# A change to a kernel

A Trainium2 kernel in raw Bass. Each change is traced through the code before it is run; then its result is given, and at the end why.

## The inputs

From the reference program:

~~~python
D_MODEL = 1024
BATCH = 1
SEQ = 512
DEPTH = 2
CHUNK = 64
N_A_LAYERS = DEPTH // 2
N_B_LAYERS = DEPTH - N_A_LAYERS
A_HEADS = 8
A_DQK = D_MODEL // 16
A_DV = D_MODEL // 8
A_QK = A_HEADS * A_DQK
A_V = A_HEADS * A_DV
A_IN = 2 * A_QK + 2 * A_V + 2 * A_HEADS
B_HEADS = 16
B_DH = D_MODEL // B_HEADS
B_DIM = B_HEADS * B_DH
LEFT_CHUNKS = 8
BAND = (LEFT_CHUNKS + 1) * CHUNK
MAX_REL = 256
N_REL = 2 * MAX_REL + 1
D_FF = -(-8 * D_MODEL // (3 * 256)) * 256
EPS = 1e-6
NEG_INIT = -1e30
DEPTH_2 = 1
HEAD_DIM = 64
DA_HEADS = 4
DA_QK = DA_HEADS * 2 * HEAD_DIM
DA_V = DA_HEADS * 2 * HEAD_DIM
NA_HEADS = 8
NA_W = NA_HEADS * HEAD_DIM
GRID_W = 64
NA_ROWS = 8
NA_COLS = 16
Q_BLOCK = 128
D_FF_2 = int(math.ceil(8 * D_MODEL / 3 / 256) * 256)
IN_COLS = 2 * DA_QK + DA_V + 3 * NA_W + 2 * D_MODEL
NEG = -1e30
_drawn_inputs = setup_inputs
def setup_inputs(seed=0):
    out = dict(first_inputs(seed))
    for name, value in second_inputs(seed + 1).items():
        if name != "x":
            out[name + "_2"] = value
    return out
def setup_inputs(seed=0):
    import zlib
    import numpy as np
    out = dict(_drawn_inputs(seed))
    spreads = {}
    factors = {'b_rel_bias': 3.807,
     'kv_norm_g': 3.245,
     'lambda_q1_2': 8.0,
     'subln_w_2': 3.631,
     'rpb_2': 4.007,
     'post_mix_w_2': 3.373,
     'pre_ffn_w_2': 3.435,
     'post_ffn_w_2': 4.84}
    for name, (base, spread) in spreads.items():
        noise = np.random.default_rng([zlib.crc32(name.encode()), seed]).standard_normal(out[name].shape)
        drawn = base * np.exp(spread * noise) if base else spread * noise
        out[name] = __import__('jax').numpy.asarray(drawn.astype(out[name].dtype))
    for name, factor in factors.items():
        out[name] = (out[name] * factor).astype(out[name].dtype)
    return out
~~~

## The kernel

This version passes the check below. Parts that the changes do not touch are left out, as marked.

~~~python
import math
from contextlib import ExitStack
import concourse.bass as bass
from concourse import mybir
F32 = mybir.dt.float32
F32R = mybir.dt.float32r
ACT = mybir.ActivationFunctionType
ALU = mybir.AluOpType
P = 128
S = 512
D = 1024
DT = D // P
TT = S // P
# ... lines 14 to 20 left out
HALVES = (12, 10)
DA_HEADS = 4
# ... lines 23 to 28 left out
SLOT = 8 * 256
# ... lines 30 to 40 left out
    st = {}
    def add(name, kind, blocks, kt=DT, squares=False):
        st[name] = Stage(name, kind, blocks, kt)
        st[name].squares = squares
# ... lines 45 to 77 left out
        x.b0, x.h0, x.r0, x.s0 = b, h, r, s
# ... lines 79 to 84 left out
        x.next = y
    return st
PIECES = (((4, 4, 4), (4, 4, 4)), ((4, 4, 2), (2, 4, 4)))
def weights_of(stage, i=0):
    if stage.kind == "rows":
        return PIECES[int(stage.name[5])][i // 3][i % 3] * 512
    return stage.kt * {"down": P, "residual": 512}.get(stage.kind, 256)
class Stream:
    def __init__(self, st, names, rate, own=False):
# ... lines 94 to 110 left out
        return next((s for s, e in enumerate(self.ended) if b in e), -1)
# ... lines 112 to 122 left out
C_STEPS, DA_STEPS = 4 * (DA_HEADS + NA_HEADS // 2), 4 * DA_HEADS
# ... lines 124 to 133 left out
def build(nc, x, a_w_in, a_b_gate, a_g_head, a_w_out, b_w_q, b_rel_bias, b_w_o, kv_norm_g, w_kv,
# ... lines 135 to 137 left out
    st = plan()
# ... lines 139 to 142 left out
    with ExitStack() as ctx:
        def sem(name):
            return ctx.enter_context(nc.semaphore(name))
        def sb(name, shape, dt=F32):
# ... lines 147 to 152 stand in the diff
        rowmax = sb("rowmax", [P, P])
        rowsum = sb("rowsum", [P, P])
        rowinv = sb("rowinv", [P, P])
        lam = sb("lam", [P, 8])
        rst = sb("rst", [P, TT, 8])
        xsq = sb("xsq", [P, TT])
        eps = sb("eps", [P, 2])
        stage = sb("stage", [P, 2, SLOT])
        wh = sb("wh", [P, 2, SLOT], F32R)
        wl = sb("wl", [P, 2, SLOT], F32R)
        res = sb("res", [P, DT, S])
        xh = sb("xh", [P, DT, S], F32R)
        xl = sb("xl", [P, DT, S], F32R)
        KB = 1024
        region_base = nc.sbuf_base
        sb("region", [P, 104 * KB // 4])
        def at(name, kb, shape, dt=F32):
            return nc.alloc_sbuf_tensor_at(name, shape, dt, offset=region_base + int(kb * KB))
# ... lines 171 to 173 left out
        acc = at("acc", 48, [P, TT, D])
# ... lines 175 to 177 left out
        gainb = at("gainb", 88, [P, D])
# ... lines 179 to 226 left out
        relb = at("relb", 40, [P, 2, 2, S])
        yh = at("yh", 0, [P, DT, S], F32R)
        yl = at("yl", 16, [P, DT, S], F32R)
# ... lines 230 to 235 stand in the diff
        yah = at("yah", 88, [P, 4, S], F32R)
        yal = at("yal", 96, [P, 4, S], F32R)
# ... lines 238 to 250 left out
        psum = ctx.enter_context(nc.psum_tensor("psum", [P, 8, S], F32))
        ext_dram = nc.dram_tensor("ext_scratch", [B_HEADS, EXT], F32, kind="Internal").ap()
        rp_dram = nc.dram_tensor("rp_scratch", [16, 5, NA_HEADS * 15, 16], F32, kind="Internal").ap()
        w_loaded = [sem("w_loaded0"), sem("w_loaded1")]
        w_hi, w_lo = sem("w_hi"), sem("w_lo")
        mm_done = sem("mm_done")
        half_done, half_out = sem("half_done"), sem("half_out")
        block_out = sem("block_out")
        n_hi, n_lo = sem("n_hi"), sem("n_lo")
        norm_sum = sem("norm_sum")
        norm_root, norm_rs, ss_zero = sem("norm_root"), sem("norm_rs"), sem("ss_zero")
        sq_src, tile_sq, ss_added = sem("sq_src"), sem("tile_sq"), sem("ss_added")
        tile_sq2, ss2_added, fin_step, fin_root, fin_res = (
            sem(n) for n in ("tile_sq2", "ss2_added", "fin_step", "fin_root", "fin_res"))
        rst_t, rst_ready, h_in = sem("rst_t"), sem("rst_ready"), sem("h_in")
        h_sig, h_act, h_full, h_hi, h_lo = sem("h_sig"), sem("h_act"), sem("h_full"), sem("h_hi"), sem("h_lo")
        m_in, m_sig, m_a, m_sum, m_hi, m_lo = (sem(n) for n in ("m_in", "m_sig", "m_a", "m_sum", "m_hi", "m_lo"))
        x_in = [sem(f"x_in{t}") for t in range(TT)]
        gain0_in, gain0_t, gain0_out = sem("gain0_in"), sem("gain0_t"), sem("gain0_out")
        gain_in, small_in, gate_in = sem("gain_in"), sem("small_in"), sem("gate_in")
        q0_in, q0_hi, q0_lo = sem("q0_in"), sem("q0_hi"), sem("q0_lo")
        x_sq, x_sq3, x_root, x_diag, x_rs = sem("x_sq"), sem("x_sq3"), sem("x_root"), sem("x_diag"), sem("x_rs")
        tab_in, tab_step, tab_out = sem("tab_in"), sem("tab_step"), sem("tab_out")
        relb_in, relb_ready = [sem("relb_in0"), sem("relb_in1")], sem("relb_ready")
        q_hi, q_lo = sem("q_hi"), sem("q_lo")
# ... lines 276 to 281 stand in the diff
        wg_hi, wg_lo, g_done, g_step, g_act = sem("wg_hi"), sem("wg_lo"), sem("g_done"), sem("g_step"), sem("g_act")
        gf_in, u_t, u_ready = sem("gf_in"), sem("u_t"), sem("u_ready")
        lam_step, lam_exp, lam_mm = sem("lam_step"), sem("lam_exp"), sem("lam_mm")
        o_step, o_ready = sem("o_step"), sem("o_ready")
        a_gm, a_s, a_d, a_mask, a_p = (sem(n) for n in ("a_gm", "a_s", "a_d", "a_mask", "a_p"))
        a_pv, a_abs, a_max, a_r, a_hs, a_sq, a_ss, a_ln, a_t, a_f, a_y, a_yt, a_hi, a_lo = (
            sem(n) for n in ("a_pv", "a_abs", "a_max", "a_r", "a_hs", "a_sq", "a_ss", "a_ln", "a_t", "a_f",
                             "a_y", "a_yt", "a_hi", "a_lo"))
        s_done, s_biased, s_exp, s_inv, s_prob = (sem(n) for n in ("s_done", "s_biased", "s_exp", "s_inv", "s_prob"))
        t_done, t_out, pv_done, y_hi, y_lo = (sem(n) for n in ("t_done", "t_out", "pv_done", "y_hi", "y_lo"))
        d_sq, d_ss, d_ln, d_rs, d_full, absd_ready, absd_scaled = (
            sem(n) for n in ("d_sq", "d_ss", "d_ln", "d_rs", "d_full", "absd_ready", "absd_scaled"))
        cs_done, cs_sq, cs_add, pm_sum, pm_root, pm_rs = (
            sem(n) for n in ("cs_done", "cs_sq", "cs_add", "pm_sum", "pm_root", "pm_rs"))
        xp_scaled, xp_res, xp_hi, xp_lo, xp_sq, xp_add, xp_zero, xp_sum, xp_root, xp_rs = (
            sem(n) for n in ("xp_scaled", "xp_res", "xp_hi", "xp_lo", "xp_sq", "xp_add", "xp_zero", "xp_sum",
                             "xp_root", "xp_rs"))
        rt_done, rt_out, row_done, row_in, row_sq, row_g, row_bias, row_ln, row_rs, ot_out, stored, gainb_in = (
            sem(n) for n in ("rt_done", "rt_out", "row_done", "row_in", "row_sq", "row_g", "row_bias", "row_ln",
                             "row_rs", "ot_out", "stored", "gainb_in"))
        EVENT = {"A_outB": 0, "down01": 1, "B_outB": 2, "down11": 3}
        SPLIT = {"x": (0, xh, xl, MIX0), "A_outB": (1, x2h, x2l, FFN0), "down01": (2, xh, xl, KVN),
                 "B_outB": (3, x2h, x2l, FFN1), "down11": (4, xh, xl, FINPRE)}
# ... lines 305 to 307 left out
        c_stream = Stream(st, c_names, C_RATE)
        def natural(tile):
            return tile.rearrange("p (r b c) -> p b r c", r=NA_ROWS, b=NCB)
# ... lines 311 to 316 stand in the diff
        OUT_W = [(wh[:, 0], wl[:, 0]), (w1h, w1l), (wh[:, 1], wl[:, 1]), (w3h, w3l)]
        OUT_ORDER = (0, 1, 2, 3, 0, 2, 1, 3)
        def part_bank(name, i):
# ... lines 320 to 334 left out
        def _(sp):
            def sources(name, i):
# ... lines 337 to 339 left out
                if s.kind == "up":
# ... lines 341 to 343 left out
                    c = HALVES[0] * P * int(name[3])
# ... lines 345 to 371 left out
            def load(s, name, j, par):
                b = s.b0 + 2 * j + par if s.blocks > 1 else s.b0
                if not isinstance(b, int) or b >= 2:
                    sp.wait_ge(w_lo, b - 1)
                if s.kind == "merge":
                    c = (b - s.b0) * P
                    for w, r, k in ((w_in[0][:, 4096:5120], 0, DT), (w_branch_a[0], DT, 4), (w_branch_b[0], DT + 4, 4)):
                        dst = stage[:, par, r * P:(r + k) * P].rearrange("p (k n) -> p k n", k=k)
                        sp.dma_start(dst, w[:, bass.ds(c, P)].rearrange("(k p) n -> p k n", p=P)
                                     ).then_inc(w_loaded[par], 16)
# ... lines 382 to 384 left out
                for a in range(2):
                    sp.dma_start(dst[:, a], src[a]).then_inc(w_loaded[par], 16)
# ... lines 387 to 478 left out
            sp.dma_start(out_t[:, TT - 1, S:D], result[:, TT - 1, S:D]).then_inc(stored, 16)
            sp.wait_ge(stored, 16 * (TT + 1))
        @block.gpsimd
        def _(pool):
            nc.gpsimd.memset(ones[:, :], 1.0).then_inc(const, 1)
# ... lines 484 to 486 left out
            nc.gpsimd.memset(eps[:, 0:1], D * EPS).then_inc(const, 1)
            nc.gpsimd.memset(eps[:, 1:2], A_DV * EPS).then_inc(const, 1)
            pool.wait_ge(const, 6)
            nc.gpsimd.affine_select(out=ident[:, :], in_=ones[:, :], compare_op=ALU.is_equal, fill=0.0,
# ... lines 491 to 508 left out
            pool.wait_ge(a_mask, A_HEADS * TT)
            for p in range(B_HEADS // 2):
# ... lines 511 to 522 stand in the diff
        @block.scalar
        def _(act):
            def split(pair, b, par, n, merges=0):
                act.wait_ge(w_loaded[par], (pair + 1) * 32 + merges * 16)
                if not isinstance(b, int) or b >= 2:
                    act.wait_ge(mm_done, b - 1)
                nc.scalar.copy(wh[:, par, 0:n], stage[:, par, 0:n]).then_inc(w_hi, 1)
# ... lines 530 to 533 left out
            def outputs(name, b, i, par):
# ... lines 535 to 537 left out
                for a in range(2 if two else 1):
# ... lines 539 to 542 left out
                    if not isinstance(used, int) or used > 0:
                        act.wait_ge(ss_added, used)
                    if name == "down11" and (not isinstance(t, int) or t >= 2):
# ... lines 546 to 548 left out
                    if name == "down01":
# ... lines 550 to 552 left out
                    if name == "down11":
                        nc.scalar.activation(work[:, 2 + par:3 + par, :], tile, ACT.Square,
                                             scale=gains[:, bass.ds(t + FINAL, 1)]).then_inc(tile_sq2, 1)
            def epilogue(name, b, i, par):
                s = st[name]
                if s.kind == "up":
# ... lines 559 to 562 left out
                    nc.scalar.copy(hidh[:, bass.ds(i, 1), :], work[:, 2 + par:3 + par, :]).then_inc(h_hi, 1)
                elif s.squares:
                    outputs(name, b, i, par)
            def merge_epilogue(j, par):
# ... lines 567 to 572 left out
                nc.scalar.copy(mgh[:, bass.ds(j, 1), :], work[:, 2 * par + 1:2 * par + 2, :]).then_inc(m_hi, 1)
            def merges_before(s, j):
                if s.kind == "merge":
                    return j + 1
                return st["C_merge"].blocks // 2 if s.b0 > st["C_merge"].b0 else 0
            def linear(name, norm=None, begun=False, between=None):
# ... lines 579 to 585 stand in the diff
                def finish(j, par):
                    if s.kind == "merge":
                        merge_epilogue(2 * j + par, par)
# ... lines 589 to 599 left out
                    step(1, 1)
                    between(1)
                run_pairs(nc.scalar, s, step, 2 if between else 1)
# ... lines 603 to 608 stand in the diff
            def split_half(name, j):
                b = st[name].b0 + j
                act.wait_ge(w_loaded[j], (b // 2 + 1) * 32)
                act.wait_ge(mm_done, st[name].b0 - 2)
                nc.scalar.copy(out_hi[name][:, j, :], stage[:, j, 0:1024]).then_inc(w_hi, 1)
            def out_and_up(name, up, root_of):
                o, u = st[name], st[up]
                def split_up(j):
                    act.wait_ge(w_loaded[j], (u.b0 // 2 + 1) * 32)
                    act.wait_ge(mm_done, o.b0 - 1 + j)
                    nc.scalar.copy(wh[:, j, 0:SLOT], stage[:, j, 0:SLOT]).then_inc(w_hi, 1)
# ... lines 620 to 630 left out
                split(u.b0 // 2 + 1, u.b0 + 2, 0, SLOT)
                epilogue(up, u.b0, 0, 0)
            def split_of(b):
# ... lines 634 to 637 left out
                split(b // 2, b, b % 2, weights_of(s), merges_before(s, (b - s.b0) // 2))
# ... lines 639 to 656 left out
            def attention_a():
                split_of(1)
                act.wait_ge(gain_t, 1)
                nc.scalar.copy(gains[:, DT:NGAIN], psum[:, 6, DT:NGAIN]).then_inc(gain_out, 1)
                act.wait_ge(lam_step, 2)
                nc.scalar.activation(lam[0:1, 2:4], lam[0:1, 0:2], ACT.Exp).then_inc(lam_exp, 1)
                act.wait_ge(g_step, 2)
                act.dma_start(gf[:, :], gi[A_HEADS:2 * A_HEADS, :]).then_inc(gf_in, 16)
                split_of(2)
# ... lines 666 to 671 stand in the diff
                nc.scalar.activation(lf[:, :], lf[:, :], ACT.Ln, bias=1.0).then_inc(g_act, 1)
                split_of(3)
                act.wait_ge(g_step, 9)
                nc.scalar.copy(gmx[:, :], gm[:, :]).then_inc(g_act, 1)
                act.wait_ge(u_t, 1)
                turned = psum[:, 6, 0:2 * TT * A_HEADS].rearrange("p (w t h) -> p w t h", w=2, t=TT)
                nc.scalar.copy(ut[:, :, :], turned[:, 0]).then_inc(u_ready, 1)
# ... lines 679 to 723 left out
            def attention_b():
# ... lines 725 to 732 left out
                for s in range(B_STEPS + 2):
# ... lines 734 to 742 left out
                    if 0 <= u < B_STEPS:
                        p, qt = divmod(u, TT)
# ... lines 745 to 811 left out
            def mixer_out():
# ... lines 813 to 850 left out
                def split_ahead(b):
                    act.wait_ge(w_loaded[b % 2], ((up20 + b) // 2 + 1) * 32 + merges * 16)
                    act.wait_ge(mm_done, cout + b + 1)
                    nc.scalar.copy(wh[:, b % 2, 0:SLOT], stage[:, b % 2, 0:SLOT]).then_inc(w_hi, 1)
# ... lines 855 to 877 left out
            def rows_of_rs(n):
                act.wait_ge(rst_t, n)
                nc.scalar.copy(rst[:, :, :], psum[:, TURN_BANK[n], 0:TT * 8].rearrange("p (t h) -> p t h", t=TT)).then_inc(rst_ready, 1)
            def attention_c():
# ... lines 882 to 892 left out
                for s in range(C_STEPS + 2):
# ... lines 894 to 901 left out
                    head = n - 1
                    if 0 <= head < DA_HEADS and part == 2:
                        act.wait_ge(d_ss, head + 1)
                        nc.scalar.activation(ss[:, :], psum[:, 6, :], ACT.Ln, bias=eps[:, 1:2]).then_inc(d_ln, 1)
                        act.wait_ge(d_ln, head + 1)
                        nc.scalar.activation(ss[:, :], ss[:, :], ACT.Exp, scale=-0.5).then_inc(d_rs, 1)
                    if 0 <= head < DA_HEADS and part == 3:
                        act.wait_ge(d_full, head + 1)
                        nc.scalar.copy(yah[:, head, :], yaw[:, head, :]).then_inc(y_hi, 1)
                    u = s - 1
                    if 0 <= u < C_STEPS:
                        qt = u % TT
                        if qt == 0 and u:
                            act.wait_ge(pv_done, C_HEAD0 + u // TT)
                        for a in range(1 if u < DA_STEPS else 2):
                            act.wait_ge(t_done, c_turns(u) + a + 1)
                            k0, k1 = key_tiles(u)
                            nc.scalar.copy(bpt[:, a, k0:k1, qt * P:(qt + 1) * P],
                                           psum[:, 6, 0:width(u)].rearrange("p (k q) -> p k q", q=P)).then_inc(t_out, 1)
                    if part == 1 and head >= 0:
# ... lines 922 to 927 stand in the diff
                    for b in c_stream.splits(s):
                        split_of(b)
                nc.scalar.preload_act_table(ACT.Sigmoid)
# ... lines 931 to 948 left out
            def tile_copy(t):
                act.wait_ge(xt_done, t + 1)
                nc.scalar.copy(res[:, t, :], psum[:, 2 + t % 5, :]).then_inc(xt_out, 1)
            act.wait_ge(gain0_t, 1)
            nc.scalar.activation(gains[:, 0:DT], psum[:, 7, 0:DT], ACT.Identity, scale=math.sqrt(D)).then_inc(gain0_out, 1)
# ... lines 954 to 958 left out
            nc.scalar.copy(wh[:, 0, 0:512], stage[:, 0, 0:512]).then_inc(q0_hi, 1)
# ... lines 960 to 962 left out
            nc.scalar.copy(wgh[:, :, :], wg[:, :, :]).then_inc(wg_hi, 1)
            act.wait_ge(w_loaded[0], 32)
            nc.scalar.copy(wh[:, 0, 512:SLOT], stage[:, 0, 512:SLOT]).then_inc(w_hi, 1)
# ... lines 966 to 981 left out
        def _(dve):
            vec = nc.vector
            def split(b, par, n):
                dve.wait_ge(w_hi, b + 1)
                vec.tensor_tensor(wl[:, par, 0:n], stage[:, par, 0:n], wh[:, par, 0:n].bitcast(F32),
                                  ALU.subtract).then_inc(w_lo, 1)
            def add_square(event, t, buf):
# ... lines 989 to 992 left out
                vec.tensor_tensor(ss[:, :], ss[:, :], work[:, buf, :], ALU.add).then_inc(ss_added, 1)
# ... lines 994 to 1080 left out
            def merge_epilogue(b, j, par):
# ... lines 1082 to 1092 left out
                vec.tensor_tensor(mgl[:, bass.ds(j, 1), :], total.unsqueeze(1),
                                  mgh[:, bass.ds(j, 1), :].bitcast(F32), ALU.subtract).then_inc(m_lo, 1)
            def split_out(b):
                dve.wait_ge(w_hi, cout + b + 1)
                hi, lo = OUT_W[b]
                vec.tensor_tensor(lo[:, 0:SLOT], stage[:, b % 2, 0:SLOT], hi[:, 0:SLOT].bitcast(F32),
                                  ALU.subtract).then_inc(w_lo, 1)
            def mixer_out():
# ... lines 1101 to 1150 left out
                split(up20, 0, SLOT)
                halves(5)
                tiles(0, 4, 7)
                split(up20 + 1, 1, SLOT)
# ... lines 1155 to 1159 left out
                split(up20 + 2, 0, SLOT)
                vec.memset(ss[:, :], 0.0).then_inc(ss_zero, 1)
                dve.wait_ge(xp_rs, 2)
                epilogue("up20", up20, 0, 0)
# ... lines 1164 to 1170 stand in the diff
                def finish(j, par):
                    b = s.b0 + 2 * j + par
                    if s.kind == "merge":
# ... lines 1174 to 1180 left out
                    step(0, 0)
                    step(0, 1)
                run_pairs(vec, s, step, 1)
# ... lines 1184 to 1189 stand in the diff
            def split_half(name, j):
                dve.wait_ge(w_hi, st[name].b0 + j + 1)
                vec.tensor_tensor(out_lo[name][:, j, :], stage[:, j, 0:1024], out_hi[name][:, j, :].bitcast(F32),
                                  ALU.subtract).then_inc(w_lo, 1)
            def out_and_up(name, up, norm_of):
                o, u = st[name], st[up]
                split(u.b0, 0, SLOT)
                for i in range(4):
                    if i == 1:
                        split(u.b0 + 1, 1, SLOT)
# ... lines 1200 to 1202 left out
                    else:
                        dve.wait_ge(mm_done, o.b0 + i // 2 + 1)
# ... lines 1205 to 1208 left out
                split(u.b0 + 2, 0, SLOT)
                epilogue(up, u.b0, 0, 0)
            def split_of(b):
# ... lines 1212 to 1215 left out
                split(b, b % 2, weights_of(s))
# ... lines 1217 to 1219 left out
            def gate_finish(b):
# ... lines 1221 to 1223 left out
                vec.scalar_tensor_tensor(out=z, in0=z, scalar=0.0, in1=otmp[:, :, :].rearrange("p t n -> p (t n)"),
                                         op0=ALU.min, op1=ALU.subtract).then_inc(o_ready, 1)
            def attention_a():
# ... lines 1227 to 1241 left out
                vec.tensor_scalar(gains[:, DT:GHEAD], gains[:, DT:GHEAD], math.sqrt(D), None, ALU.mult).then_inc(gain_ready, 1)
# ... lines 1243 to 1250 left out
                vec.tensor_tensor(lam[0:1, 4:5], lam[0:1, 3:4], lam[0:1, 2:3], ALU.subtract).then_inc(lam_step, 1)
# ... lines 1252 to 1333 left out
            def attention_b():
# ... lines 1335 to 1340 left out
                for s in range(B_STEPS + 3):
                    p, qt = divmod(s, TT)
# ... lines 1343 to 1354 left out
                    if qt == 2 and p >= 1:
                        dve.wait_ge(y_hi, p)
                        vec.tensor_tensor(yl[:, p - 1, :], psum[:, 7, :], yh[:, p - 1, :].bitcast(F32),
                                          ALU.subtract).then_inc(y_lo, 1)
# ... lines 1359 to 1371 left out
            def norm_scale(k):
                dve.wait_ge(norm_root, k)
                vec.reciprocal(rs[:, :], rs[:, :]).then_inc(norm_rs, 1)
                if k != 4:
                    vec.memset(ss[:, :], 0.0).then_inc(ss_zero, 1)
# ... lines 1377 to 1393 left out
            def rows(name):
                s, half = st[name], int(name[5])
                def row_ready(c, t):
                    if t < TT - 1:
                        dve.wait_ge(row_done, 3 * (2 * half + c) + t + 1)
# ... lines 1399 to 1404 stand in the diff
                        vec.scalar_tensor_tensor(out=result[:, t, c], in0=acc[:, t, c], scalar=rowrs[:, 1, t:t + 1],
                                                 in1=result[:, t, c], op0=ALU.mult, op1=ALU.add).then_inc(ot_out, 1)
                for i in range(s.blocks):
                    b = s.b0 + i + 1
                    if i + 1 < s.blocks:
                        split(b, b % 2, weights_of(s, i + 1))
                    elif s.next:
                        split(b, b % 2, weights_of(s.next))
                    if half == 1 and i == 4:
                        dve.wait_ge(row_sq, TT)
                        vec.tensor_scalar(rowrs[:, 0, :], rowsq[:, 0, :], 1.0 / D, EPS, ALU.mult, ALU.add
# ... lines 1416 to 1420 left out
                    for t in range(TT):
                        piece, ps = acc[:, t, c * S:(c + 1) * S], psum[:, bank + t, :]
                        row_ready(c, t)
                        if half == 0:
                            last = vec.tensor_copy(piece, ps)
                        else:
                            if t == 0:
                                dve.wait_ge(block_out, st["down20"].b0 + 6)
                            last = vec.tensor_tensor(piece, piece, ps, ALU.add).then_inc(row_in, 1)
# ... lines 1430 to 1452 left out
            def attention_c():
# ... lines 1454 to 1464 left out
                for s in range(C_STEPS + 3):
                    n, qt = divmod(s, TT)
                    head = n - 1
                    if s < C_STEPS:
                        if s < DA_STEPS:
                            dve.wait_ge(absd_scaled, n + 1)
                        elif qt == 0:
                            dve.wait_ge(rpt_in[n % 2], 256 * ((n - DA_HEADS) // 2 + 1))
# ... lines 1473 to 1491 left out
                    if qt == 3 and 0 <= head < DA_HEADS:
                        dve.wait_ge(d_rs, head + 1)
# ... lines 1494 to 1496 left out
                    if qt == 0 and 1 <= head <= DA_HEADS:
                        dve.wait_ge(y_hi, C_HEAD0 + head)
                        vec.tensor_tensor(yal[:, head - 1, :], yaw[:, head - 1, :],
                                          yah[:, head - 1, :].bitcast(F32), ALU.subtract).then_inc(y_lo, 1)
                    if qt == 2 and head >= DA_HEADS:
                        dve.wait_ge(y_hi, C_HEAD0 + head + 1)
                        vec.tensor_tensor(natural(ybl[:, head - DA_HEADS, :]), by_block(psum[:, 7, :], True),
                                          natural(ybh[:, head - DA_HEADS, :].bitcast(F32)),
                                          ALU.subtract).then_inc(y_lo, 1)
# ... lines 1506 to 1510 left out
                    if s == DA_STEPS + 2:
                        dve.wait_ge(pv_done, C_HEAD0 + DA_HEADS)
                        vec.memset(bpt[:, :, 1, 3 * P:4 * P], 0.0).then_inc(pt_zero, 1)
                    if s < C_STEPS:
# ... lines 1515 to 1525 left out
                                                     in1=rows[0], op0=ALU.mult, op1=ALU.add).then_inc(s_prob, 1)
                        else:
# ... lines 1528 to 1533 stand in the diff
            def squares_of(t):
                dve.wait_ge(x_in[t], 16)
# ... lines 1536 to 1544 left out
            vec.tensor_tensor(wl[:, 0, 0:512], stage[:, 0, 0:512], wh[:, 0, 0:512].bitcast(F32),
                              ALU.subtract).then_inc(q0_lo, 1)
            tile_lo(1)
            dve.wait_ge(wg_hi, 1)
            vec.tensor_tensor(wgl[:, :, :], wg[:, :, :], wgh[:, :, :].bitcast(F32), ALU.subtract).then_inc(wg_lo, 1)
            dve.wait_ge(w_hi, 1)
            vec.tensor_tensor(wl[:, 0, 512:SLOT], stage[:, 0, 512:SLOT], wh[:, 0, 512:SLOT].bitcast(F32),
                              ALU.subtract).then_inc(w_lo, 1)
# ... lines 1553 to 1579 left out
        def _(pe):
            mm = nc.tensor.matmul
# ... lines 1582 to 1607 left out
            def out_of(b):
                if isinstance(b, int) and 0 <= b - st["up21"].b0 < 2:
                    return st["down20"].b0 + 3
                return b - 1
            def multiply(name, b, par, first, bank=None):
                s = st[name]
                pe.wait_ge(w_lo, b + 1)
                if bank is None:
                    bank = 2 * par
                    if not isinstance(b, int) or b >= 2:
                        pe.wait_ge(block_out, out_of(b))
                if first:
                    sem_, count = ready(name)
# ... lines 1621 to 1626 stand in the diff
                        for k in range(kt):
                            if first and t == 0:
                                pe.wait_ge(sem_, count + k + 1)
                            last = three(o, inh[:, k, t * P:(t + 1) * P], inl[:, k, t * P:(t + 1) * P],
                                         whp[:, k * 256:(k + 1) * 256], wlp[:, k * 256:(k + 1) * 256],
                                         k == 0, k == kt - 1)
                elif s.kind == "down":
                    for k in range(kt):
                        if first:
                            pe.wait_ge(sem_, count + k + 1)
                        last = three(psum[:, 2 * par, :], whp[:, k * P:(k + 1) * P], wlp[:, k * P:(k + 1) * P],
                                     inh[:, k, :], inl[:, k, :], k == 0, k == kt - 1)
                else:
                    order = [(a, k) for k in range(kt) for a in range(2)] if first else [
                        (a, k) for a in range(2) for k in range(kt)]
                    for a, k in order:
# ... lines 1643 to 1645 left out
                        last = three(psum[:, 2 * par + a, :], whp[:, c:c + P], wlp[:, c:c + P],
                                     inh[:, k, :], inl[:, k, :], k == 0, k == kt - 1)
                last.then_inc(mm_done, 1)
            def unit(s, i, u):
                b = s.b0 + i
                par = b % 2
                if u == 0:
                    pe.wait_ge(w_lo, b + 1)
                    pe.wait_ge(block_out, b - 1)
                inh, inl = inputs(s.name)
                whp, wlp = wh[:, par], wl[:, par]
# ... lines 1657 to 1670 left out
                if u == s.units - 1:
                    last.then_inc(mm_done, 1)
# ... lines 1673 to 1675 left out
            def attention_a():
                for k in range(DT):
# ... lines 1678 to 1682 left out
                    if k == 2:
                        pe.wait_ge(w_lo, 1)
# ... lines 1685 to 1688 left out
                    if k == DT - 1:
                        last.then_inc(mm_done, 1)
# ... lines 1691 to 1768 left out
            def attention_b():
# ... lines 1770 to 1775 left out
                for s in range(B_STEPS + 2):
                    p, qt = divmod(s, TT)
# ... lines 1778 to 1811 left out
            def attention_c():
# ... lines 1813 to 1819 left out
                for s in range(C_STEPS + 2):
                    n, qt = divmod(s, TT)
                    head = n - 1
                    if s < C_STEPS:
                        if qt == 0 and n % 2 == 0:
# ... lines 1825 to 1829 left out
                        for a in range(2):
                            rows = slice(DH * a, DH * a + DH)
                            mm(psum[:, 4 + a, 0:width(s)], t[rows, n % 4, qt * P:(qt + 1) * P],
                               t[rows, 4 + n % 4, k0 * P:k1 * P], start=True, stop=True).then_inc(s_done, 1)
                    if head >= 0 and qt == 1:
                        pe.wait_ge(t_out, c_turns(TT * n))
                        pe.wait_ge(y_lo, C_HEAD0 + head)
                        if head < DA_HEADS:
                            pe.wait_ge(block_out, st[f"C_va{head // 2}"].b0 + 1)
                        else:
                            pe.wait_ge(v_in, 512 * ((head - DA_HEADS) // 2 + 1))
                        if head < DA_HEADS:
                            for k in range(TT):
                                last = mm(psum[:, 7, :], cva[:, k, head * P:(head + 1) * P], bpt[:, 0, k, :],
                                          start=(k == 0), stop=(k == TT - 1))
                        else:
                            if head == DA_HEADS:
                                pe.wait_ge(pt_zero, 1)
                            for k, q0, q1 in ((1, 0, 4), (2, 1, 4), (0, 0, 2), (3, 2, 4)):
                                for a in range(2):
                                    c = (head - DA_HEADS) * P + DH * a
                                    last = mm(psum[DH * a:DH * a + DH, 7, q0 * P:q1 * P], cvb[:, k, c:c + DH],
# ... lines 1852 to 1860 stand in the diff
                    if summing:
                        units_of(c_stream, s, 1, 3)
                    for a in range(2):
                        if 0 <= u < C_STEPS and (a == 0 or u >= DA_STEPS):
# ... lines 1865 to 1867 left out
                            if a == 0 and summing:
                                pe.wait_ge(d_ln, head + 1)
# ... lines 1870 to 1881 left out
            def merge(b, par, first=False):
                pe.wait_ge(w_lo, b + 1)
                pe.wait_ge(block_out, b - 1)
                k = 0
                for bank, inh, inl, kt in ((0, xh, xl, DT), (1, yah, yal, 4), (2, ybh, ybl, 4)):
                    if first and bank == 2:
                        pe.wait_ge(block_out, b)
                        pe.wait_ge(y_lo, C_HEAD0 + DA_HEADS + NA_HEADS // 2)
# ... lines 1890 to 1893 left out
                last.then_inc(mm_done, 1)
            def out_and_up(name, up, norm):
# ... lines 1896 to 1900 left out
                def quarter(i):
                    j = i // 2
                    if i % 2 == 0:
                        pe.wait_ge(w_lo, o.b0 + j + 1)
# ... lines 1905 to 1915 left out
                    last.then_inc(mm_done if i % 2 else half_done, 1)
                def pair(m, b):
                    if m == 0:
                        pe.wait_ge(w_lo, u.b0 + b + 1)
# ... lines 1920 to 1926 left out
                    if m == 3:
                        last.then_inc(mm_done, 1)
# ... lines 1929 to 1957 left out
            def norm_total(k):
# ... lines 1959 to 1962 left out
                mm(psum[:, 4, :], ones[:, :], ss[:, :], start=True, stop=True).then_inc(norm_sum, 1)
            def mixer_out():
# ... lines 1965 to 1973 left out
                def half_up(b, h, a, ks=range(DT)):
                    for k in ks:
                        if b == 0 and (h == 1 or a == 0):
                            pe.wait_ge(xp_lo, 8 * h + k + 1)
                        c = (a * DT + k) * P
                        last = three(psum[:, 2 * b + a, HALF[h]], wh[:, b, c:c + P], wl[:, b, c:c + P],
                                     xh[:, k, HALF[h]], xl[:, k, HALF[h]], k == 0, k == DT - 1)
                    return last
                for h in range(8):
                    if h < 4:
                        pe.wait_ge(w_lo, cout + h + 1)
# ... lines 1985 to 2000 left out
                    if h == 4:
                        half_product(4, 1, range(4))
                        pe.wait_ge(cs_add, 8)
                        mm(psum[:, 4, HALF[0]], ones[:, :], ss[:, HALF[0]], start=True, stop=True).then_inc(pm_sum, 1)
                    half_product(h, 1, range(4 if h == 4 else 0, DT)).then_inc(cs_done if h < 4 else mm_done, 1)
                for b in range(2):
                    pe.wait_ge(w_lo, up20 + b + 1)
# ... lines 2008 to 2019 stand in the diff
                last.then_inc(mm_done, 1)
                half_up(1, 1, 0, range(2))
                pe.wait_ge(xp_add, 16)
                mm(psum[:, 7, HALF[1]], ones[:, :], ssx[:, HALF[1]], start=True, stop=True).then_inc(xp_sum, 1)
                half_up(1, 1, 0, range(2, DT))
                half_up(1, 1, 1).then_inc(mm_done, 1)
# ... lines 2026 to 2059 left out
            def rows(name):
                s, half = st[name], int(name[5])
                sem_, count = ready(name)
                for i in range(s.blocks):
                    c, m = divmod(i, 3)
                    par, bank, k0, kn = (s.b0 + i) % 2, TT * ((half + c) % 2), sum(PIECES[half][c][:m]), PIECES[half][c][m]
                    pe.wait_ge(w_lo, s.b0 + i + 1)
# ... lines 2067 to 2071 left out
                    if m < 2:
# ... lines 2073 to 2081 left out
                        last.then_inc(mm_done, 1)
                    else:
                        if c == 0:
                            pe.wait_ge(sem_, count + s.kt)
                        for t in range(TT):
                            for kk in range(kn):
                                last = product(kk, t)
                            last.then_inc(row_done if t < TT - 1 else mm_done, 1)
# ... lines 2090 to 2147 left out
~~~

## The check

Each version is built for the chip and then run in the instruction-level simulator with its race detector on. The run must end, and the outputs must be finite and agree with the reference within bounds. A version can fail by a data race, a semaphore race, a deadlock, NaN or inf, wrong values, a read of memory that it has not written, or a refusal by the build. The simulator fills memory that was never written with NaN and refuses most reads of bytes that still belong to an earlier tile.

## Change 1, to the kernel above

~~~diff
--- before.py
+++ after.py
@@ -147,6 +147,7 @@
             return ctx.enter_context(nc.sbuf_tensor(name, shape, dt))
         ident = sb("ident", [P, P])
         ones = sb("ones", [P, P])
+        ones_r = sb("ones_r", [P, P], F32R)
         gains = sb("gains", [P, NGAIN + DT])
         ss = sb("ss", [P, S])
         rs = sb("rs", [P, S])
@@ -230,6 +231,10 @@
         cva = at("cva", 16, [P, TT, 512])
         qkb = at("qkb", 24, [P, DT, S])
         cvn = at("cvn", 82, [P, TT, 256])
+        ssh = at("ssh", 86, [P, S], F32R)
+        ssl = at("ssl", 62, [P, S], F32R)
+        ownh = at("ownh", 50, [P, HALVES[1] * P], F32R)
+        ownl = at("ownl", 55, [P, HALVES[1] * P], F32R)
         cvb = at("cvb", 40, [P, TT, 512])
         absd = at("absd", 56, [P, 896])
         rpt = at("rpt", 72, [P, 2, 2, 5, P])
@@ -276,6 +281,7 @@
         rpt_in = [sem("rpt_in0"), sem("rpt_in1")]
         rp_out = sem("rp_out")
         v_in, pt_zero = sem("v_in"), sem("pt_zero")
+        ones_ready, d_hi, d_lo = sem("ones_ready"), sem("d_hi"), sem("d_lo")
         const = sem("const")
         gain_t, gain_out, gain_ready = sem("gain_t"), sem("gain_out"), sem("gain_ready")
         xt_done, xt_out = sem("xt_done"), sem("xt_out")
@@ -311,6 +317,7 @@
         def by_block(tile, turned=False):
             v = tile.rearrange("p (b r c) -> p b r c", r=NA_ROWS, b=NCB)
             return v[:, :, ::-1, ::-1] if turned else v
+        OWN = ("down01", "down11")
         TURN_BANK = {1: 6, 2: 4}
         HALF = [slice(0, S // 2), slice(S // 2, S)]
         cout, up20 = st["C_out"].b0, st["up20"].b0
@@ -511,12 +518,12 @@
                 pool.wait_ge(relb_in[p % 2], 16 * (p // 2 + 1))
                 nc.gpsimd.memset(relb[0:CHUNK, p % 2, :, 0:CHUNK], UP * NEG).then_inc(relb_ready, 1)
             pool.wait_ge(relb_ready, B_HEADS // 2)
-            pool.wait_ge(mm_done, st["down11"].b0)
+            pool.wait_ge(mm_done, st["down11"].b0 + 2)
             nc.gpsimd.iota(absd[:, :], pattern=[[2, 896]], base=-768, channel_multiplier=-2,
                            allow_small_or_imprecise_dtypes=True).then_inc(absd_ready, 1)
             pool.wait_ge(gainb_in, 16)
             for c in range(2):
-                for t in range(TT):
+                for t in range(TT - c):
                     piece = acc[:, t, c * S:(c + 1) * S]
                     pool.wait_ge(row_sq, TT * c + t + 1)
                     nc.gpsimd.tensor_tensor(piece, piece, gainb[:, c * S:(c + 1) * S], ALU.mult).then_inc(row_g, 1)
@@ -579,7 +586,8 @@
                 s = st[name]
                 def step(j, par):
                     b = s.b0 + 2 * j + par
-                    split(s.b0 // 2 + j + par, b + 1, 1 - par, weights_of(s), merges_before(s, j + par))
+                    if not (name in OWN and isinstance(j, int) and j == par == 0):
+                        split(s.b0 // 2 + j + par, b + 1, 1 - par, weights_of(s), merges_before(s, j + par))
                     if norm and isinstance(j, int) and j == par == 0:
                         norm()
                     finish(j, par)
@@ -603,6 +611,9 @@
                 step(last, 0)
                 if s.next:
                     split(s.next.b0 // 2, s.next.b0, 0, weights_of(s.next), merges_before(s.next, 0))
+                if s.next and s.next.name in OWN:
+                    act.wait_ge(w_loaded[1], (s.next.b0 // 2 + 1) * 32)
+                    nc.scalar.copy(ownh[:, :], stage[:, 1, 0:HALVES[1] * P]).then_inc(w_hi, 1)
                 if name == "C_merge":
                     split_out(1)
                 finish(last, 1)
@@ -666,6 +677,7 @@
                 nc.scalar.preload_act_table_set(LN_EXP)
                 act.wait_ge(const, 9)
                 nc.scalar.copy(selr[:, :, :], sel[:, :, :]).then_inc(g_act, 1)
+                nc.scalar.copy(ones_r[:, :], ones[:, :]).then_inc(ones_ready, 1)
                 act.wait_ge(g_step, 3)
                 nc.scalar.activation(lf[:, :], lf[:, :], ACT.Exp, scale=-1.0).then_inc(g_act, 1)
                 act.wait_ge(g_act, 2)
@@ -922,6 +934,8 @@
                         act.wait_ge(pv_done, C_HEAD0 + head + 1)
                         if head < DA_HEADS:
                             nc.scalar.activation(ss[:, :], psum[:, 7, :], ACT.Square).then_inc(d_sq, 1)
+                            act.wait_ge(d_sq, head + 1)
+                            nc.scalar.copy(ssh[:, :], ss[:, :]).then_inc(d_hi, 1)
                         else:
                             nc.scalar.copy(natural(ybh[:, head - DA_HEADS, :]),
                                            by_block(psum[:, 7, :], True)).then_inc(y_hi, 1)
@@ -1164,7 +1178,8 @@
             def linear(name, norm=None, begun=False):
                 s = st[name]
                 def step(j, par):
-                    split(s.b0 + 2 * j + par + 1, 1 - par, weights_of(s))
+                    if not (name in OWN and isinstance(j, int) and j == par == 0):
+                        split(s.b0 + 2 * j + par + 1, 1 - par, weights_of(s))
                     if norm and isinstance(j, int) and j == par == 0:
                         norm()
                     finish(j, par)
@@ -1184,6 +1199,10 @@
                 step(last, 0)
                 if s.next:
                     split(s.next.b0, 0, weights_of(s.next))
+                if s.next and s.next.name in OWN:
+                    dve.wait_ge(w_hi, s.next.b0 + 2)
+                    vec.tensor_tensor(ownl[:, :], stage[:, 1, 0:HALVES[1] * P], ownh[:, :].bitcast(F32), ALU.subtract
+                                      ).then_inc(w_lo, 1)
                 if name == "C_merge":
                     split_out(1)
                 finish(last, 1)
@@ -1399,6 +1418,11 @@
                     else:
                         dve.wait_ge(mm_done, s.b0 + 3 * c + 3)
                 def to_output(t):
+                    if t == TT - 1:
+                        piece = acc[:, t, S:D]
+                        dve.wait_ge(row_sq, TT + t + 1)
+                        dve.wait_ge(row_g, TT + t)
+                        vec.tensor_tensor(piece, piece, gainb[:, S:D], ALU.mult).then_inc(row_g, 1)
                     dve.wait_ge(row_rs, t + 1)
                     dve.wait_ge(row_g, TT + t + 1)
                     for c in (slice(0, S), slice(S, D)) if t == TT - 1 else (slice(0, D),):
@@ -1528,6 +1552,9 @@
                             for a in range(2):
                                 vec.tensor_scalar(rows[a], rows[a], rowinv[:, g + a:g + a + 1], None,
                                                   ALU.mult).then_inc(s_prob, 1)
+                    if qt == 1 and 0 <= head < DA_HEADS:
+                        dve.wait_ge(d_hi, head + 1)
+                        vec.tensor_tensor(ssl[:, :], ss[:, :], ssh[:, :].bitcast(F32), ALU.subtract).then_inc(d_lo, 1)
                 vec.memset(ss[:, :], 0.0).then_inc(ss_zero, 1)
                 linear("C_merge")
             vec.memset(ss[:, :], 0.0).then_inc(ss_zero, 1)
@@ -1621,6 +1648,8 @@
                 inh, inl = inputs(name)
                 kt = s.kt
                 whp, wlp = wh[:, par], wl[:, par]
+                if name in OWN and isinstance(b, int) and b == s.b0 + 1:
+                    whp, wlp = ownh, ownl
                 if s.kind in ("tokens", "gate"):
                     for t in range(TT):
                         o = psum[:, bank + t // 2, 256 * (t % 2):256 * (t % 2) + 256]
@@ -1852,9 +1881,11 @@
                                               bpt[:, a, k, q0 * P:q1 * P], start=(k == 1), stop=(k == 3))
                         last.then_inc(pv_done, 1)
                     if 0 <= head < DA_HEADS and qt == 2:
-                        pe.wait_ge(d_sq, head + 1)
+                        pe.wait_ge(ones_ready, 1)
+                        pe.wait_ge(d_lo, head + 1)
                         pe.wait_ge(t_out, c_turns(s - 1))
-                        mm(psum[:, 6, :], ones[:, :], ss[:, :], start=True, stop=True).then_inc(d_ss, 1)
+                        mm(psum[:, 6, :], ones_r[:, :], ssl[:, :], start=True, stop=False)
+                        mm(psum[:, 6, :], ones_r[:, :], ssh[:, :], start=False, stop=True).then_inc(d_ss, 1)
                     units_of(c_stream, s, 0, 3)
                     u = s - 1
                     summing = 0 <= head < DA_HEADS and qt == 2
@@ -2008,12 +2039,13 @@
                     pe.wait_ge(cs_sq, 14 + 2 * b)
                     half_up(b, 0, 0)
                     if b == 0:
+                        half_up(0, 0, 1, range(3))
                         pe.wait_ge(cs_add, 16)
                         mm(psum[:, 5, HALF[1]], ones[:, :], ss[:, HALF[1]], start=True, stop=True).then_inc(pm_sum, 1)
                     else:
                         pe.wait_ge(xp_add, 8)
                         mm(psum[:, 6, HALF[0]], ones[:, :], ssx[:, HALF[0]], start=True, stop=True).then_inc(xp_sum, 1)
-                    half_up(b, 0, 1)
+                    half_up(b, 0, 1, range(0 if b else 3, DT))
                 for k in range(DT):
                     for a in range(2):
                         last = half_up(0, 1, a, (k,))
~~~

### Trace

1. The hunks in order.
 - `ones_r` [128,128] F32R, 512 bytes per partition.
 - Overlays `ssh` (86 KB), `ssl` (62 KB), `ownh` (50 KB), `ownl` (55 KB).
 - Semaphores `ones_ready`, `d_hi`, `d_lo`; tuple `OWN`.
 - Pool: the `absd` iota waits for `b0 + 2`; the gain loop drops t=3 of c=1.
 - ScalarE and VectorE `linear`: the first split is skipped for `OWN` and made at the end of the previous stage into `ownh`/`ownl`.
 - ScalarE: `ones_r` copy, and `ssh` copy after the Square.
 - VectorE: last gain multiply in `to_output`, `ssl` subtract at qt 1.
 - PE: own weights for block b0+1, two F32R matmuls into bank 6, and part of `half_up(0, 0, 1)` moved ahead of the bank 5 sum.

2. Space. The list from `ident` to `region` is printed whole. Six 16384-byte tensors are 98304 and region is 106496, together 204800. `ident`, `ones`, `rowmax`, `rowsum`, `rowinv` and `ones_r` add 3072; `ss` and `rs` 4096; `lam`, `rst`, `xsq`, `eps` 184, or 224 padded to 32. That is 212192. The Trainium skill (SBUF) gives 224 KiB minus 16 KiB scratch, about 208 KiB, so about 600 bytes remain for `gains`, or about 150 columns. `NGAIN` is not printed. `gains` is filled from turned rows, `psum[:, 6, DT:NGAIN]`; if one 128-row turn makes them, 136 columns take 544 bytes and it fits. No refusal is shown.

3. Overlay extents. `ssh` is 86–88: `cvn` ends at 82+4=86 and `yah` starts at 88. `ssl` is 62–64, while `absd` is 56 to 59.5. `ownh` is 50–55 and `ownl` 55–60, each 1280*4 bytes. Printed overlaps with these are `acc` (48–64) and `absd` (with `ownl`). `acc` belongs to the `rows` stages after C, later than all of them. The remaining `at` lines are left out, so other neighbours stay unseen.

4. Does iota overwrite `ownl` while down11 reads it? Block b0+1 is the reader, and its finish makes `mm_done` b0+2. Pool now waits for `st["down11"].b0 + 2`, so the last read is over. The old value b0 would have raced; the moved wait covers it. C's first VectorE step waits for `absd_scaled`, which comes later, and iota needs nothing from C, so no cycle appears.

5. Own split counts, with B the down stage's b0 (even, as `b0 // 2` pairs imply). ScalarE at the end of up01: split B gives `w_hi` B+1, then `w_loaded[1]` at (B/2+1)*32, which is block B+1's load, then `w_hi` B+2. VectorE: split B waits for B+1, own waits for `s.next.b0 + 2` and makes `w_lo` B+2. The load of B+1 needs `w_lo` >= B, reached once block B-1 is split in the earlier step, so the wait is satisfiable. Step (0,0) of down01 skips its split; step (0,1) splits B+2 awaiting `w_hi` B+3, consistent. The load of B+3 into stage 1 waits for `w_lo` B+2, after the own subtract read it.

6. PE side: `pe.wait_ge(w_lo, b + 1)` with b=B+1 waits for B+2, so both own halves are written. Slices `k*P` for k 0–9 cover 1280 columns. The test needs `b` as a Python int. PE's linear loop is left out; ScalarE and VectorE run the first pair unrolled (`run_pairs(..., 1)`), and nothing printed contradicts this for PE. A second use for down11: ScalarE overwrites `ownh` after `mm_done` >= B'-1, far past down01's block, so write-after-read is ordered. VectorE's `ownl` follows `w_hi` from that same copy.

7. Gain multiply. Pool now makes 4+3=7 `row_g`. `to_output(3)` waits for `row_sq` 8 and `row_g` 7, multiplies, making 8, then waits for 8. Waits at t=0,1,2 are 5,6,7, all from Pool. The VectorE increment is ordered behind Pool's seventh, so a given count has one meaning. `gainb` is ordered through Pool's own `gainb_in` wait. The in-place overwrite follows the square (`row_sq` 8). The following read waits on the semaphore, which the Trainium skill (VectorE) demands for same-engine read-after-write.

8. `ones_r`: written after `const` 9, read after `ones_ready`. Both matmul operands are F32R. The sum is 1·ssl + 1·ssh, and hi plus lo keeps the precision of the split used elsewhere.

9. Head 0 in C: n=1, steps s=4..7. ScalarE at s=5: Square makes `d_sq` 1, wait, copy, `d_hi` 1. VectorE at the end of its s=5: waits for `d_hi` 1, writes `ssl`, `d_lo` 1. PE at s=6: waits for `d_lo` 1, two matmuls, `d_ss` 1. ScalarE at s=6 overwrites `ss` after `d_ss` 1, hence after VectorE's read. Head 3: s=17, count 4, PE at s=18, same shape.

10. Can VectorE's new wait close a cycle? ScalarE's Square in s=5 follows the bank 6 copy for u=4, which needs PE's turn of u=4, so the probabilities of step 4. The `s_prob` lines sit under `if s < C_STEPS` ahead of the new op, so step 4's rows appear to come by VectorE's s=5, before the wait. The product for head 0 needs `y_lo` C_HEAD0+0 and turns below 4, earlier still. ScalarE's stream splits come after the Square. PE's stream units in s=5 rest on left-out schedule lines; no printed line makes them need VectorE's s=6.

11. Reuse. Next Square at s=9: `ssh` was read by PE before `d_ss` 1, which ScalarE awaited. `ssl`: VectorE awaited `d_rs` 1 at s=7. Bank 6: PE waits for `t_out` of `c_turns(s - 1)` before the pair, `start=True` first and accumulate second, and the later turn waits for `d_ln`. The matmuls complete in order, so `d_ss` on the second covers both.

12. `half_up` move. For b=0 the first three k of bank 1 now precede `cs_add` 16. Is bank 1 free at `cs_sq` 14? The pair of waits 14 and 16 guards banks 0,1 and 2,3 respectively, matching two squares per block with h=7 in the later pair; the bank map is left out. `half_up(0,0,0)` has awaited the `xp_lo` values up to 8, so all inputs exist. Bank 5's sum sits between k=2 and k=3 of the bank 1 group; a different bank, so its bits are untouched. k 0–2 and 3–7 cover DT once; b=1 keeps 0–7.

13. Weighing. No printed line shows a fault. Residual risks are unseen overlays under `ownh`, `ownl`, `ssh` and `ssl`, PE's loop form, and bank 1's readers at `cs_sq` 14; a race would be the likeliest failure. The riskiest new access is `ownl` against `absd`, closed by `pool.wait_ge(mm_done, st["down11"].b0 + 2)`. The forecast is a pass.

Verdict before the run: it passes the check (chance of passing: 73 in 100).

### Result

The version passed the check. It also gave the right result on a Trainium2 chip.

## Why change 1 passed

A near version failed with a data race:

~~~text
RaceCondition: Single-core race (core 0)
WRITE(absd_118) without proper synchronization with prior op WRITE(ownl_116) which is DVE instruction #787, but this WRITE is only synchronized with DVE instructions through #780.
Prior Instruction I-4861 : DVE TensorTensor wait:S[w_hi]>=106 out=[dt.float32r@ownl_116_set:[[1280, 128], [1, 1280]]] in=[dt.float32@stage_set+2048:[[4096, 128], [1, 1280]], dt.float32@ownh_115_set:[[1280, 128], [1, 1280]]] op=AluOpType.subtract  update:S[w_lo]++1
Current Instruction I-1049 :  PL Iota wait:S[mm_done]>=104 out=[dt.float32@absd_118_set:[[896, 128], [1, 896]]] pattern=[[2, 896]] base=-768 channel_multiplier=-2  update:S[absd_ready]++1
~~~

From that version to this one:

~~~diff
--- before.py
+++ after.py
@@ -519,5 +519,5 @@
                 nc.gpsimd.memset(relb[0:CHUNK, p % 2, :, 0:CHUNK], UP * NEG).then_inc(relb_ready, 1)
             pool.wait_ge(relb_ready, B_HEADS // 2)
-            pool.wait_ge(mm_done, st["down11"].b0)
+            pool.wait_ge(mm_done, st["down11"].b0 + 2)
             nc.gpsimd.iota(absd[:, :], pattern=[[2, 896]], base=-768, channel_multiplier=-2,
                            allow_small_or_imprecise_dtypes=True).then_inc(absd_ready, 1)
~~~

`ownl` is placed at 55 KB with 1280 four-byte columns, so it covers 55 to 60 KB. `absd` sits at 56 KB with 896 columns, 56 to 59.5 KB, so every byte of `absd` lies inside `ownl`. VectorE writes `ownl` near the end of the stage before a down stage, and Pool's iota writes `absd` afterwards. Nothing but a semaphore orders the two engines.

In the near version Pool waited for `st["down11"].b0`, which the message prints as `wait:S[mm_done]>=104`. The subtract waits for `w_hi` 106, that is b0+2, so b0 is 104. A count of 104 says that blocks up to 103 are multiplied; none of those multiplications needs the `ownl` subtract. The simulator says so: Pool was synchronized with VectorE only through #780, and the `ownl` write is #787.

Here Pool waits for `st["down11"].b0 + 2`, 106. Block 105 is the one that takes `whp, wlp = ownh, ownl`, and `multiply` first does `pe.wait_ge(w_lo, b + 1)`, 106, which the subtract increments. So `mm_done` at 106 follows both the write of `ownl` and PE's read of it. The overlap comes from the code, the missing order from the message.

The trace in hindsight. The forecast was right. Step 4 decided it: it named the iota against `ownl`, said that the old value b0 would have raced, and closed it with the moved wait; the near version's message confirms that pair. Steps 2 (the size of `gains`), 3 (unseen overlays), 6 (PE's loop form), 10 (stream units) and 12 (readers of bank 1) rested on left-out lines or a guess. The pass settles that the build found space and that the simulator met no race, deadlock or wrong value there. The chip run gave the right result; it does not by itself show the absence of a race.

To carry over. When a new buffer is overlaid on a region that a later instruction of another engine overwrites, recount that instruction's wait so that it covers the new buffer's write and last read, here block b0+1, hence `b0 + 2`.
